# A change to a kernel

A Trainium2 kernel in raw Bass. Each change is traced through the code before it is run; then its result is given, and at the end why.

## The inputs

From the reference program:

~~~python
D_MODEL = 1024
BATCH = 1
SEQ = 512
DEPTH = 2
CHUNK = 64
Q_BLOCK = 128
MEM_LEN = 256
MLA_HEADS = 8
QK_NOPE_DIM = 64
QK_ROPE_DIM = 32
V_HEAD_DIM = 64
Q_LORA_RANK = 256
KV_LORA_RANK = 256
MLA_WIDTH = MLA_HEADS * V_HEAD_DIM
CONV_WIDTH = D_MODEL - MLA_WIDTH
CONV_TAPS = 31
IN_COLS = Q_LORA_RANK + KV_LORA_RANK + QK_ROPE_DIM + 2 * CONV_WIDTH
XA_HEADS = 4
XA_HEAD_DIM = D_MODEL // XA_HEADS
FFN_HIDDEN = ((8 * D_MODEL + 3 * 256 - 1) // (3 * 256)) * 256
ALPHA = (2.0 * DEPTH) ** 0.25
BETA = (8.0 * DEPTH) ** -0.25
ROPE_BASE = 10000.0
LN_EPS = 1e-5
RMS_EPS = 1e-6
DEPTH_2 = 1
HEAD_DIM = 64
ATTN_PAIRS = ((128, 1), (512, 4), (2048, 16))
ATTN_GROUPS = 3
ATTN_HEADS_PER_GROUP = 8
ATTN_BLOCK = 64
ROPE_THETA = 10000.0
RET_HEADS = 8
RET_QK_DIM = 64
RET_V_DIM = 128
RET_CHUNK = 128
MOE_GROUPS = 8
MOE_EXPERTS_PER_GROUP = 8
MOE_N_EXPERTS = MOE_GROUPS * MOE_EXPERTS_PER_GROUP
MOE_TOP_K = 2
MOE_HIDDEN = 512
MOE_BLOCK = 128
NORM_EPS = 1e-6
def setup_inputs(seed=0):
    out = dict(first_inputs(seed))
    for name, value in second_inputs(seed + 1).items():
        if name != "x":
            out[name + "_2"] = value
    return out
def setup_inputs(seed=0):
    import zlib
    import numpy as np
    out = dict(_drawn_inputs(seed))
    spreads = {}
    factors = {'mix_b_in': 4.368,
     'mla_q_norm': 8.0,
     'mla_kv_norm': 8.0,
     'conv_dw_b': 3.391,
     'conv_norm_g': 4.239,
     'conv_norm_b': 5.552,
     'norm_mix_w_2': 2.918,
     'b_branch_gate_2': 8.0,
     'ret_gn_w_2': 5.31,
     'norm_moe_w_2': 2.952,
     'moe_b_group_2': 6.906,
     'moe_b_expert_2': 7.187,
     'norm_final_w_2': 2.786}
    for name, (base, spread) in spreads.items():
        noise = np.random.default_rng([zlib.crc32(name.encode()), seed]).standard_normal(out[name].shape)
        drawn = base * np.exp(spread * noise) if base else spread * noise
        out[name] = jnp.asarray(drawn.astype(out[name].dtype))
    for name, factor in factors.items():
        out[name] = (out[name] * factor).astype(out[name].dtype)
    return out
~~~

## The kernel

This version passes the check below. Parts that the changes do not touch are left out, as marked.

~~~python
from contextlib import ExitStack, nullcontext
import numpy as np
import concourse.bass as bass
from concourse import mybir
F32 = mybir.dt.float32
F32R = mybir.dt.float32r
I32 = mybir.dt.int32
BF16 = mybir.dt.bfloat16
F16 = mybir.dt.float16
ALU = mybir.AluOpType
ACT = mybir.ActivationFunctionType
AX = mybir.AxisListType
P = 128
S = 512
NT = S // P
D = 1024
KD = D // P
DEPTH = 2
BANK = 512
MEM = 256
MT = MEM // P
HEADS, NOPE, ROPE, VDIM = 8, 64, 32, 64
# ... lines 23 to 26 left out
TAPS = 31
PAD = TAPS - 1
XH = 4
XHD = D // XH
# ... lines 31 to 36 left out
AH, AHD, NG = 8, 64, 3
DIL = 4
WINDOWS = ((128, 1), (512, 4), (2048, 16))
RH, RQK, RV = 8, 64, 128
GROUPS, PER_GROUP = 8, 8
EXPERTS = GROUPS * PER_GROUP
EH = 512
CAP = 64
# ... lines 45 to 49 left out
FAR = 1024.0
VCOLS = NG * P
PC_LAYER = 1 + 2 * CT + 4 + CT * TAPS + 3 * CT
PC_KR, PC_UA, PC_UG, PC_QN, PC_W = 0, 1, 1 + CT, 1 + 2 * CT, 5 + 2 * CT
# ... lines 54 to 65 left out
    def then_inc(self, semaphore, by):
        return self
class Lane:
# ... lines 69 to 73 left out
    def wait_ge(self, semaphore, value):
        if value and self.seen.get(semaphore, 0) < value:
            self.seen[semaphore] = value
            if self.engine is not None:
                self.engine.wait_ge(self.net.handles[semaphore], value)
    def tick(self, *mark):
        semaphore = f"{self.stage}_{self.name}_done"
        self.count += 1
        self.latest = (semaphore, self.count)
        self.net.note(mark, self.latest)
        return self.net.handles.get(semaphore), 1
    def lands(self, semaphore, *mark):
        self.net.landed[semaphore] = self.net.landed.get(semaphore, 0) + 16
        self.net.note(mark, (semaphore, self.net.landed[semaphore]))
        return self.net.handles.get(semaphore), 16
# ... lines 89 to 92 left out
    def matmul(self, *a, **k):
        return self.engine.matmul(*a, **k) if self.engine is not None else Nothing()
    def transpose(self, *a, **k):
        return self.engine.transpose(*a, **k) if self.engine is not None else Nothing()
    def activation(self, *a, **k):
        return self.engine.activation(*a, **k) if self.engine is not None else Nothing()
# ... lines 99 to 102 left out
    def tensor_tensor(self, *a, **k):
        return self.engine.tensor_tensor(*a, **k) if self.engine is not None else Nothing()
    def scalar_tensor_tensor(self, *a, **k):
        return self.engine.scalar_tensor_tensor(*a, **k) if self.engine is not None else Nothing()
    def tensor_tensor_reduce(self, *a, **k):
        return self.engine.tensor_tensor_reduce(*a, **k) if self.engine is not None else Nothing()
    def tensor_tensor_scan(self, *a, **k):
        return self.engine.tensor_tensor_scan(*a, **k) if self.engine is not None else Nothing()
# ... lines 111 to 120 left out
    def dma_start(self, *a, **k):
        return self.engine.dma_start(*a, **k) if self.engine is not None else Nothing()
# ... lines 123 to 128 left out
class Banks:
    def __init__(self, net):
        self.net, self.free = net, [(n, None) for n in range(8)]
    def take(self, e, *product):
        n, mark = self.free.pop(0)
# ... lines 134 to 139 left out
class Net:
# ... lines 141 to 153 left out
    def at(self, *mark):
        return self.marks.get(mark, (None, 0)) if self.counting else self.marks[mark]
    def bank(self, *product):
        return self.psum[self.bank_of[product]] if product in self.bank_of or not self.counting else self.psum[0]
    def semaphores(self):
        for stage in STAGES:
            for lane in LANES:
                if any(v[0] == f"{stage}_{lane}_done" for v in self.marks.values()):
                    self.semaphore(f"{stage}_{lane}_done")
        for name in self.landed:
            self.semaphore(name)
    def semaphore(self, name):
# ... lines 166 to 169 left out
        at = (self.nc.sbuf_base + 31) // 32 * 32
# ... lines 171 to 174 left out
    def rounded(self, x):
        return bass.AP(self.twins[x.tensor.name], x.offset, x.ap)
    def carve_from(self, offset):
        self.taken = offset
    def carve(self, name, *free, parts=P, dt=F32, twin=False):
        n = int(np.prod(free))
        words = -(-(n if dt in (F32, I32) else (n + 1) // 2) // 8) * 8
        at = self.work_at + 4 * self.taken
        self.taken += words
        assert self.taken <= WORK, self.taken / 256
        t = self.nc.alloc_sbuf_tensor_at(name, [parts, n], dt, offset=at)
        if twin:
            self.twins[t.name] = self.nc.alloc_sbuf_tensor_at(f"{name}_rounded", [parts, n], F32R, offset=at)
        v = t[:, :]
        if len(free) == 2:
            v = v.rearrange("p (a b) -> p a b", a=free[0])
        if len(free) == 3:
            v = v.rearrange("p (a b c) -> p a b c", a=free[0], b=free[1])
        if len(free) == 4:
            v = v.rearrange("p (a b c d) -> p a b c d", a=free[0], b=free[1], c=free[2])
        return v
    def memory(self):
# ... lines 197 to 218 left out
        self.xT = self.sb_twin("xT", [P, KD, S])
# ... lines 220 to 223 left out
        carve, carve_from = self.carve, self.carve_from
# ... lines 225 to 300 left out
        self.ks = [carve(f"ks{j}", NG, S) for j in range(2)]
# ... lines 302 to 343 left out
        self.mT = carve("mT", KD, S, twin=True)
        carve_from(merge_tail)
        self.mT_low = carve("mT_low", KD, S, twin=True)
        self.merge_gates = [carve(f"merge_gates{j}", S) for j in range(4)]
        assert self.taken <= XT_LOW_AT
        W = GROUPS + EXPERTS
        carve_from(ret_at)
        self.hn_low, self.hn_high = carve("hn_low", NT, D, twin=True), carve("hn_high", NT, D, twin=True)
# ... lines 352 to 358 stand in the diff
        self.down8, self.iota64 = carve("down8", 8), carve("iota64", EXPERTS)
        self.logits = carve("logits", NT, W)
# ... lines 361 to 364 left out
        self.extra, self.ends = (carve(n, EXPERTS) for n in ("extra", "ends"))
        self.first_local = carve("first_local", NT, 2)
# ... lines 367 to 373 left out
        self.chosen = [carve(f"chosen{j}", NT, 2, CAP, twin=True) for j in range(2)]
# ... lines 375 to 382 left out
        self.rank, self.wide = (carve(n, NT, EXPERTS) for n in ("rank", "wide"))
# ... lines 384 to 390 stand in the diff
        self.xeT = [carve(f"xeT{j}", KD, 2, CAP) for j in range(2)]
# ... lines 392 to 451 left out
        for half in range(2):
# ... lines 453 to 455 left out
        for half in range(2):
# ... lines 457 to 463 left out
        for half in range(2):
# ... lines 465 to 497 left out
    def load_piece(self, e, n):
        name, slot, marks = self.slots[n]
        w = self.plan[n][1]
        for mark in marks:
            e.wait_ge(*self.at(*mark))
        if n == self.up_pieces[EXPERTS - 1]["moe_w3_2"][0]:
            rows = KD // 2
# ... lines 505 to 509 left out
    def load_first_reused(self, e, n):
        halves = []
        for piece in (n, n + 1):
            name, _, marks = self.slots[piece]
            to, w, rows = self.expert_piece(piece), self.plan[piece][1], self.piece_rows(piece) // 2
            halves.append((piece, f"piece_{name}_landed", marks, to, w, rows))
        e.wait_ge(*self.at("half_used", 0))
        for piece, landed, _, to, w, rows in halves:
            e.dma_start(to[:, 0:rows, :], w[:, 0:rows, :]).then_inc(*e.lands(landed, "half_landed", piece))
        for piece, landed, marks, to, w, rows in halves:
# ... lines 520 to 523 left out
        before = -1 if n == self.early else self.split_rank[n] - 3
# ... lines 525 to 566 left out
    def product(self, e, out, lhs, rhs, kt, first=True, last=True):
        for k in range(kt):
# ... lines 569 to 574 left out
            for n, (x, y) in enumerate(terms):
                ins = e.matmul(out, x, y, start=(first and k == 0 and n == 0),
                               stop=(last and k == kt - 1 and n == len(terms) - 1))
        return ins
    def transposes(self, e, bank, blocks, width=P, lo=0):
        for j, block in enumerate(blocks):
            ins = e.transpose(bank[:, j * width:(j + 1) * width], block, self.ident[lo:lo + width, lo:lo + width])
# ... lines 582 to 585 left out
        at = slice(half * S // 2, (half + 1) * S // 2)
        return lambda k: (self.xT[:, k, at], self.xT_low[:, k, at])
    def two_by_halves_pe(self, e, n, banks, key, marks):
        for half in range(2):
            for c in range(2):
# ... lines 591 to 594 left out
                ins = self.product(e, banks[c][:, half * S // 2:(half + 1) * S // 2], self.piece_cols(n, c * P, P),
# ... lines 596 to 607 left out
    def open_transposes(self, e, bank, blocks):
        for j, block in enumerate(blocks):
            ins = e.matmul(bank[:, j * P:(j + 1) * P], block, self.ident[:, :], is_transpose=True, start=(j == 0),
# ... lines 611 to 620 left out
    def rows_to_T_act(self, e, key, i, dst, parts=(0, 4)):
        for b in parts:
            src = self.bank(key, i, b)[:, :].rearrange("p (j c) -> p j c", j=4)
            e.wait_ge(*self.at(key, "turned", i, b))
            self.high_of(e, dst[:, b:b + 4, i * P:(i + 1) * P], src).then_inc(*e.tick(key, "high", i, b))
    def rows_to_T_dve(self, e, key, i, dst, low, parts=(0, 4)):
        for b in parts:
            src = self.bank(key, i, b)[:, :].rearrange("p (j c) -> p j c", j=4)
# ... lines 629 to 666 left out
    def out_tile_pe(self, e, key, kt, lhs, lhs_ready, half, k0, n, i):
        rows = self.piece_rows(n)
        last = k0 + rows == kt
        bank = self.psum[self.bank_of[key, half, i]] if k0 else self.banks.take(e, key, half, i)
# ... lines 671 to 673 left out
        self.product(e, bank[:, :], lambda k: lhs(k0 + k, i), self.piece_cols(n, 0, BANK), rows,
                     first=(k0 == 0), last=last).then_inc(*e.tick(key, "sum", half, i, k0))
# ... lines 676 to 680 left out
        for half in range(2):
# ... lines 682 to 711 left out
    def project_out_dve(self, e, key, label, kt, scale, normed, x_from, after=None, begun=0, late=0):
        pieces = 2 * len(range(0, kt, SLOT // BANK))
        first = max(pieces // 2, 3 if normed else 0)
# ... lines 715 to 757 left out
        for name, dst, src in (("pos", self.pos_i, a["positions"][0].partition_broadcast(P)),
                               ("freq", self.freq, a["c_freq"]), ("cols", self.cols[:, :], a["cols"]),
                               ("swap_q", self.swap_q[:, :], a["c_swap_q"]), ("mask_q", self.mask_q, a["c_mask_q"])):
# ... lines 761 to 849 left out
        bank = self.banks.take(e, "q_turn", layer, g)
# ... lines 851 to 857 left out
        bank = self.banks.take(e, "q_swap", layer, g)
# ... lines 859 to 863 left out
        bank = self.banks.take(e, "q", layer, h // 2)
# ... lines 865 to 868 left out
        bank = self.banks.take(e, "k", layer, h // 2)
# ... lines 870 to 885 left out
        rows = slice(h % 2 * NOPE, (h % 2 + 1) * NOPE)
# ... lines 887 to 898 left out
        rows = slice(h % 4 * ROPE, (h % 4 + 1) * ROPE)
# ... lines 900 to 915 left out
        l, banks, at = layer, self.banks, self.at
# ... lines 917 to 961 left out
        bank = banks.take(e, "kr_swap", l)
# ... lines 963 to 1035 left out
        bank = self.banks.take(e, "zT", layer, i)
# ... lines 1037 to 1098 left out
        l, at = layer, self.at
# ... lines 1100 to 1188 left out
        l, at = layer, self.at
# ... lines 1190 to 1276 left out
        bank = self.bank("zT", layer, i)
# ... lines 1278 to 1317 left out
        l, banks, at = layer, self.banks, self.at
# ... lines 1319 to 1397 left out
        l, at, a = layer, self.at, self.a
# ... lines 1399 to 1442 left out
        l, at = layer, self.at
# ... lines 1444 to 1535 left out
        for half in range(2):
# ... lines 1537 to 1590 left out
        l, at, a = layer, self.at, self.a
# ... lines 1592 to 1625 left out
        l, at = layer, self.at
# ... lines 1627 to 1669 left out
        for mark in ready:
# ... lines 1671 to 1695 left out
        bank = self.bank("a_qk", pair, n)
# ... lines 1697 to 1713 left out
        half, part, label = n // 4, n % 2, "retention gate"
# ... lines 1715 to 1748 left out
        bank, x = self.banks.take(e, "a_v", pair, n), self.x_tile(n)
# ... lines 1750 to 1762 left out
        half, label = n // 4, "retention gate"
# ... lines 1764 to 1864 left out
        bank = self.banks.take(e, "apT", n, 2)
# ... lines 1866 to 1870 left out
        bank = self.banks.take(e, "ay", pair) if r == 0 else self.bank("ay", pair)
# ... lines 1872 to 1887 left out
        a, at = self.a, self.at
# ... lines 1889 to 1918 left out
        at = 4 * ((2 * n + hh) % 4)
# ... lines 1920 to 1979 left out
        for half in range(2):
# ... lines 1981 to 1996 left out
        bank = self.banks.take(e, "rs", h, j)
# ... lines 1998 to 2005 left out
        banks, at = self.banks, self.at
# ... lines 2007 to 2036 left out
        bank = self.banks.take(e, label, c4)
# ... lines 2038 to 2048 left out
        for name, dst, src in (("ahead", self.ahead, a["c_ahead"]), ("behind", self.behind, a["c_behind"]),
                               ("cos", self.cos_r, a["c_cos_a"]),
                               ("sin", self.sin_r, a["c_sin_a"]),
                               ("decays", self.root[:, 0:2, :], a["decays"].partition_broadcast(P))):
            e.dma_start(dst, src).then_inc(*e.lands("side_loads", "r_tables", name))
        self.load_norm(e, "ret_norm", a["ret_gn_w_2"][0], None, "ffn1b", "normed", NT - 1)
    def retention_act(self, e):
        e.begin("retention")
        at = self.at
# ... lines 2058 to 2074 left out
        for half in range(2):
# ... lines 2076 to 2084 left out
        for half in range(2):
# ... lines 2086 to 2094 left out
        for h in range(RH):
# ... lines 2096 to 2098 left out
            for i in range(NT):
                dst = self.head_rows(i, h)
# ... lines 2101 to 2141 left out
        at = (NT - 1 - j) * P
# ... lines 2143 to 2148 left out
    def retention_dve(self, e):
        e.begin("retention")
        at = self.at
# ... lines 2152 to 2191 left out
        for half in range(2):
            rows = self.y_ret[half]
# ... lines 2194 to 2205 left out
        for h in range(RH):
# ... lines 2207 to 2224 left out
            for i in range(NT):
                dst = self.head_rows(i, h)
# ... lines 2227 to 2232 left out
    def retention_pool(self, e):
        e.begin("retention")
        e.dma_start(self.slot_table.rearrange("(b c) o -> b (c o)", c=CAP),
                    self.a["c_no_row"].rearrange("(b c) o -> b (c o)", c=CAP)).then_inc(*e.lands("no_rows", "no_rows"))
# ... lines 2237 to 2252 left out
    def merge_pe(self, e):
        e.begin("merge")
        banks, at = self.banks, self.at
        y_of = {"attention": (lambda k: (self.y_attT[:, k, :], self.y_attT_low[k]), NT, [("ay_split", pair) for pair in range(4)]),
                "retention": (lambda k: (self.y_retT[:, k, :], self.y_retT_low[:, k, :]), KD, self.x_marks("y_retT"))}
        for c0, branch in self.merge_groups():
# ... lines 2259 to 2271 left out
            for c in (c0, c0 + 1):
                bank = banks.take(e, "m_branch", branch, c)
                e.wait_ge(*self.piece_ready(n))
                for mark in ready:
                    e.wait_ge(*at(*mark))
# ... lines 2277 to 2290 left out
        at = self.at
# ... lines 2292 to 2315 left out
        at = self.at
# ... lines 2317 to 2340 left out
                self.hn_split_dve(e, 0)
        self.project_out_dve(e, "merge_out", "mixer out", KD, 1.0, False, lambda i: ("ffn1b", "normed", i), normed)
# ... lines 2343 to 2373 stand in the diff
            ins = e.transpose(bank[:, 0:P], self.ident[:, :], self.ident[:, :])
        ins.then_inc(*e.tick("pe", key))
        self.banks.give((key,), "pe", key)
# ... lines 2377 to 2383 stand in the diff
    def rows_to_T_pe_f32(self, e, i):
        for b in (0, 4):
            bank = self.banks.take(e, "hnT", i, b)
            e.wait_ge(*self.at("moe_norm", "rms", i))
            self.transposes(e, bank, [self.hn_low[:, i, (b + j) * P:(b + j + 1) * P] for j in range(4)]).then_inc(
                *e.tick("pe", "hnT", i, b))
            self.banks.give(("hnT", i, b), "hnT", i, b)
    def router_act(self, e):
        e.begin("router")
        a, at = self.a, self.at
        e.wait_ge(*at("m_sum", KD - 1))
        for name, dst, src in (("tri", self.tri, a["c_tri"]),
                               ("w", self.router_w, a["router_w"].rearrange("(p t) n -> p t n", p=P)),
                               ("b", self.router_b, a["router_b"].partition_broadcast(P)),
# ... lines 2398 to 2406 stand in the diff
        self.hn_turned_act(e, NT - 1)
# ... lines 2408 to 2410 left out
    def hn_split_dve(self, e, i):
        e.wait_ge(*self.at("pe", "hnT", i, 4))
        e.wait_ge(*self.at("hn_high", i))
        self.low_of(e, self.hn_low[:, i, :], self.hn_low[:, i, :], self.hn_high[:, i, :]).then_inc(*e.tick("hn_split", i))
    def hn_turned_act(self, e, i):
        for b in (0, 4):
            e.wait_ge(*self.at("pe", "hnT", i, b))
            e.activation(self.xT[:, b:b + 4, i * P:(i + 1) * P],
                         self.bank("hnT", i, b)[:, :].rearrange("p (j c) -> p j c", j=4), ACT.Copy).then_inc(
                *e.tick("hnT", i, b))
    def router_pool(self, e):
# ... lines 2422 to 2424 left out
        e.memset(self.ones, 1.0).then_inc(*e.tick("ones"))
        for i in range(NT):
            self.root_pool(e, i, 1, "moe_norm", i)
    def first_best(self, e, out, scores, best):
# ... lines 2429 to 2433 left out
        e.tensor_tensor(self.t8, scores, best.unsqueeze(2).broadcast_to([P, NT, 8]), ALU.is_equal).then_inc(*e.tick())
# ... lines 2435 to 2439 left out
        e.tensor_tensor(out, down, top.unsqueeze(2).broadcast_to([P, NT, 8]), ALU.is_equal).then_inc(*e.tick())
    def row(self, x, n):
        return x.unsqueeze(1).broadcast_to([P, NT, n])
    def router_dve(self, e):
        e.begin("router")
        at = self.at
        W = GROUPS + EXPERTS
        logits, oh_g, ohs, wide = self.logits, self.oh_g, self.ohs, self.wide
        gmax, m1, m2 = self.v4[0], self.v4[3], self.v4[4]
        e.wait_ge(*at("router_tables", "iota"))
        e.tensor_copy(self.spread_room(self.slot_order), self.spread(self.iota64)).then_inc(*e.tick())
        e.wait_ge(*e.own())
        e.tensor_scalar(self.from_far, self.slot_order, -1.0, FAR, ALU.mult, ALU.add).then_inc(*e.tick())
        for i in range(1, NT):
            self.hn_split_dve(e, i)
        e.wait_ge(*at("pe", "router"))
        e.tensor_tensor(logits, self.bank("router")[:, 0:NT * W].rearrange("p (i w) -> p i w", i=NT),
                        self.row(self.router_b, W), ALU.add).then_inc(*e.tick("logits"))
        self.first_best(e, oh_g, logits[:, :, 0:GROUPS], gmax)
        e.wait_ge(*e.own())
        e.tensor_tensor(wide.rearrange("p i (e g) -> p i e g", e=PER_GROUP),
                        logits[:, :, GROUPS:].rearrange("p i (g e) -> p i e g", g=GROUPS),
                        oh_g.unsqueeze(2).broadcast_to([P, NT, PER_GROUP, GROUPS]), ALU.mult).then_inc(*e.tick())
# ... lines 2463 to 2469 left out
        self.first_best(e, ohs[1], s8, m2)
# ... lines 2471 to 2477 stand in the diff
        ranks = self.bank("rank")[:, 0:NT * EXPERTS].rearrange("p (i e) -> p i e", i=NT)
        e.scalar_tensor_tensor(out=self.first_local, in0=self.both[:, :, 0:2], scalar=FAR, in1=ranks[:, :, 0:2],
                               op0=ALU.mult, op1=ALU.subtract).then_inc(*e.tick("first_local"))
        e.wait_ge(*e.own())
        self.chosen_dve(e, 0, self.first_local)
        e.scalar_tensor_tensor(out=self.local.rearrange("p i e -> p (i e)"), in0=self.both.rearrange("p i e -> p (i e)"),
                               scalar=FAR, in1=self.bank("rank")[:, 0:NT * EXPERTS], op0=ALU.mult,
                               op1=ALU.subtract).then_inc(*e.tick("local"))
    def spread(self, slots):
        return slots.rearrange("p (a d b) -> p d b a", a=4, d=2)
    def spread_room(self, columns):
        return columns.rearrange("p (d b a) -> p d b a", d=2, b=8)
    def ranked_dve(self, e):
        rank, gmax, m1, m2, d_ = self.rank, self.v4[0], self.v4[3], self.v4[4], self.v4[5]
        e.tensor_tensor(self.g8, self.logits[:, :, 0:GROUPS], gmax.unsqueeze(2).broadcast_to([P, NT, 8]),
                        ALU.subtract).then_inc(*e.tick("g8"))
        e.tensor_tensor(d_, m2, m1, ALU.subtract).then_inc(*e.tick("apart"))
        e.tensor_copy(rank.rearrange("p i e -> p (i e)"), self.bank("rank")[:, 0:NT * EXPERTS]).then_inc(
            *e.tick("rank_copied"))
    def counts_dve(self, e):
        at = self.at
        ends, extra = self.ends, self.extra
        count = self.bank("count")[:, 0:EXPERTS]
        e.wait_ge(*at("pe", "count"))
        e.tensor_scalar(extra, count, float(CAP), None, ALU.is_gt).then_inc(*e.tick())
        for m in range(2, S // CAP):
            e.wait_ge(*e.own())
# ... lines 2505 to 2511 stand in the diff
        e.wait_ge(*e.own())
        e.tensor_tensor(self.e15, ends.unsqueeze(1).broadcast_to([P, MORE, EXPERTS]),
                        self.iota64[:, 0:MORE].unsqueeze(2).broadcast_to([P, MORE, EXPERTS]), ALU.is_le).then_inc(*e.tick())
        e.wait_ge(*e.own())
        e.tensor_reduce(self.more_f[:, 0:MORE], self.e15, AX.X, ALU.add).then_inc(*e.tick())
        e.wait_ge(*e.own())
        e.tensor_scalar(self.more_f[:, 0:MORE], self.more_f[:, 0:MORE], float(EXPERTS - 1), None, ALU.min).then_inc(*e.tick())
        e.wait_ge(*e.own())
        e.tensor_copy(self.more_f[:, MORE:MORE + 1], ends[:, EXPERTS - 1:EXPERTS]).then_inc(*e.tick())
        e.wait_ge(*e.own())
        e.tensor_copy(self.more_i, self.more_f).then_inc(*e.tick("more"))
    def gates_dve(self, e):
        at = self.at
# ... lines 2525 to 2542 left out
    def picks_dve(self, e, n):
        pick = self.picks[n]
        e.wait_ge(*e.own())
        e.tensor_tensor(pick.rearrange("p i (g e) -> p i g e", g=GROUPS),
                        self.oh_g.unsqueeze(3).broadcast_to([P, NT, GROUPS, PER_GROUP]),
                        self.ohs[n].unsqueeze(2).broadcast_to([P, NT, GROUPS, PER_GROUP]), ALU.mult).then_inc(*e.tick())
        self.picked_dve(e, self.v4[7 + 2 * n], n, self.rank)
        self.picked_dve(e, self.v4[8 + 2 * n], n, self.row(self.iota64, EXPERTS))
    def slots_dve(self, e, n):
        rk, ex, bg, fl = self.v4[7 + 2 * n], self.v4[8 + 2 * n], self.v4[11], self.v4[12]
        self.picked_dve(e, bg, n, self.row(self.begins, EXPERTS))
        e.wait_ge(*e.own())
        e.tensor_scalar(fl, rk, float(CAP), None, ALU.is_ge).then_inc(*e.tick())
        e.wait_ge(*e.own())
        e.scalar_tensor_tensor(out=bg, in0=bg, scalar=float(EXPERTS - 1), in1=ex, op0=ALU.add,
                               op1=ALU.subtract).then_inc(*e.tick())
        e.wait_ge(*e.own())
        e.tensor_tensor(bg, bg, fl, ALU.mult).then_inc(*e.tick())
        e.wait_ge(*e.own())
        e.tensor_tensor(bg, bg, ex, ALU.add).then_inc(*e.tick())
        e.wait_ge(*e.own())
        e.scalar_tensor_tensor(out=self.slot_f[n], in0=bg, scalar=float(CAP), in1=rk, op0=ALU.mult,
# ... lines 2565 to 2578 stand in the diff
                                   start=(i == 0 and part == 0), stop=(i == NT - 1 and part == 1))
            ins.then_inc(*e.tick("pe", "rows", q, half))
            self.banks.give(("rows", q, half), "rows", q, half)
    def rows_T_pe(self, e, q):
        for half in range(2):
            bank = self.banks.take(e, "xeT", q, half)
            e.wait_ge(*self.at("rows", q, half))
            self.transposes(e, bank, [self.rows[:, half * BANK + j * P:half * BANK + (j + 1) * P] for j in range(4)]
                            ).then_inc(*e.tick("pe", "xeT", q, half))
            self.banks.give(("xeT", q, half), "xeT", q, half)
    def hidden_pe(self, e, n, wg, wu):
        self.banks.take(e, "hidden", n)
        for half in range(2):
# ... lines 2592 to 2597 left out
    def hidden_sum_pe(self, e, n, wg, wu, ks):
        bank, x = self.bank("hidden", n), self.xeT[n // 2 % 2]
        for k in ks:
            for part, w in ((0, wg), (1, wu)):
                ins = e.matmul(bank[part * CAP:(part + 1) * CAP, :], x[:, k, n % 2, :], w(k),
                               start=(k == 0), stop=(k == KD - 1))
        if ks[-1] < KD - 1:
            return ins.then_inc(*e.tick())
        ins.then_inc(*e.tick("pe", "hidden", n))
        self.banks.give(("hidden", n), "hidden", n)
    def hidden_T_pe(self, e, n):
        bank = self.banks.take(e, "ehidT", n)
        e.wait_ge(*self.at("hidden", n))
        self.transposes(e, bank, [self.hids[n % 2][:, j * P:(j + 1) * P] for j in range(EH // P)], CAP, CAP).then_inc(
            *e.tick("pe", "ehidT", n))
        self.banks.give(("ehidT", n), "ehidT", n)
    def out_pe(self, e, n, wd):
        bank, hT = self.banks.take(e, "out", n), self.ehidT[n % 2]
        e.wait_ge(*self.at("ehidT", n))
        for k in range(EH // P):
            for half in range(2):
                ins = e.matmul(bank[half * CAP:(half + 1) * CAP, :], hT[:, k, :],
                               wd[:, k, half * BANK:(half + 1) * BANK], start=(k == 0), stop=(k == EH // P - 1))
        ins.then_inc(*e.tick("pe", "out", n))
# ... lines 2622 to 2624 left out
    def upper(self, pieces):
        views = [self.expert_piece(p) for p in pieces]
        rows = KD // len(views)
        return lambda k: views[k // rows][:, k % rows, :]
    def experts_pe(self, e):
# ... lines 2630 to 2633 left out
        p01, p2h0, h12, memory = self.pair_slots
# ... lines 2635 to 2640 left out
        self.add_slot("12", h12, high[1], high[2])
        self.add_slot("xT", self.xT[:, :, :].rearrange("p k s -> p (k s)"), ("pe", "router"))
# ... lines 2643 to 2667 stand in the diff
        self.upper_pe(e, last - 1)
        self.last_upper_pe(e, last)
        self.lower_pe(e, last - 1)
        self.hidden_T_pe(e, last)
        self.lower_pe(e, last)
# ... lines 2673 to 2676 left out
        for half in range(2):
# ... lines 2678 to 2686 left out
    def slot_index_pe(self, e):
        bank = self.banks.take(e, "slot_index")
        e.wait_ge(*self.at("slot_rows"))
        e.transpose(bank[:, 0:BLOCKS], self.slot_rows.rearrange("b h c -> b (h c)"), self.ident[0:BLOCKS, 0:BLOCKS]).then_inc(
            *e.tick("pe", "slot_index"))
        self.banks.give(("slot_index",), "slot_index")
    def upper_pe(self, e, ex):
        gate, up = self.up_pieces[ex]["moe_w1_2"], self.up_pieces[ex]["moe_w3_2"]
        for piece in gate + up:
            e.wait_ge(*self.at("landed", piece))
        self.hidden_pe(e, ex, self.upper(gate), self.upper(up))
        for piece in gate + up:
            self.release(e, piece)
    def lower_pe(self, e, ex):
        d = self.down_pieces[ex]
# ... lines 2702 to 2709 stand in the diff
    def silu_act(self, e, n):
        e.wait_ge(*self.at("pe", "hidden", n))
        if n >= 2:
            e.wait_ge(*self.at("hidden", n - 2))
        e.activation(self.silus[n % 2], self.bank("hidden", n)[0:CAP, :], ACT.Silu).then_inc(*e.tick("e_silu", n))
    def hidden_T_act(self, e, n):
        e.wait_ge(*self.at("pe", "ehidT", n))
        e.activation(self.ehidT[n % 2].rearrange("p a b -> p (a b)"), self.bank("ehidT", n)[:, 0:4 * CAP],
                     ACT.Copy).then_inc(*e.tick("ehidT", n))
    def out_act(self, e, n):
        e.wait_ge(*self.at("pe", "out", n))
        if n >= OUTS:
            e.wait_ge(*self.at("stored", n - OUTS))
        else:
            e.wait_ge(*self.at("slots", 1))
        e.activation(self.outs[n % OUTS], self.bank("out", n)[:, :], ACT.Copy).then_inc(*e.tick("out", n))
    def out_pool(self, e, n, semaphore):
# ... lines 2727 to 2729 left out
        e.indirect_dma_start(out=self.y_rows[:, :], in_=self.outs[n % OUTS], in_offset=None,
                             out_offset=bass.IndirectOffsetOnAxis(ap=self.slot_index[:, n:n + 1], axis=0),
                             bounds_check=2 * 2 * S - 1, oob_is_err=False).then_inc(
            *e.lands(f"{semaphore}{n % OUTS}", "stored", n))
    def experts_pool(self, e):
        e.begin("experts")
        e.wait_ge(*self.at("no_rows"))
        e.wait_ge(*self.at("router_tables", "iota"))
# ... lines 2738 to 2744 left out
        for at in range(2 * NT):
# ... lines 2746 to 2755 left out
        e.activation(self.v4[5], self.v4[5], ACT.Exp).then_inc(*e.tick("apart_exp"))
    def experts_act(self, e):
# ... lines 2758 to 2776 stand in the diff
        self.silu_act(e, last - 1)
        self.hidden_T_act(e, last - 1)
        self.silu_act(e, last)
        self.hidden_T_act(e, last)
        self.out_act(e, last - 1)
        self.out_act(e, last)
    def rows_T_dve(self, e, q):
        for half in range(2):
            e.wait_ge(*self.at("pe", "xeT", q, half))
            e.tensor_copy(self.xeT[q % 2][:, 4 * half:4 * half + 4, :, :].rearrange("p a b c -> p (a b c)"),
                          self.bank("xeT", q, half)[:, :]).then_inc(*e.tick("xeT", q, half))
    def hidden_dve(self, e, n):
        e.wait_ge(*self.at("e_silu", n))
        if n >= 2:
            e.wait_ge(*self.at("pe", "ehidT", n - 2))
        out = self.hids[n % 2].rearrange("p (t a) -> p t a", t=EH // P)
        silu, up = (v.rearrange("p (a t) -> p t a", t=EH // P)
                    for v in (self.silus[n % 2], self.bank("hidden", n)[CAP:2 * CAP, :]))
        e.tensor_tensor(out, silu, up, ALU.mult).then_inc(
            *e.tick("hidden", n))
    def slot_index_dve(self, e):
        e.wait_ge(*self.at("slot_table"))
        for half in range(2):
            e.tensor_scalar(self.spread_room(self.slot_rows[:, half, :]), self.spread(self.slots_in), float(half), None,
                            ALU.add).then_inc(*(e.tick("slot_rows") if half else e.tick()))
        e.wait_ge(*self.at("pe", "slot_index"))
# ... lines 2803 to 2831 stand in the diff
        for j in range(MORE):
            n = EXPERTS + j
            if j % 2 == 0:
                self.gather_pe(e, n // 2)
                self.rows_T_pe(e, n // 2)
# ... lines 2837 to 2849 left out
    def more_dve(self, e):
        e.begin("more")
        for j in range(MORE):
            n = EXPERTS + j
            if j % 2 == 0:
                self.more_chosen_dve(e, n)
                self.rows_T_dve(e, n // 2)
            self.hidden_dve(e, n)
    def chosen_dve(self, e, q, local):
        for i in range(NT):
# ... lines 2860 to 2866 stand in the diff
        for n in (first, first + 1):
            base = float(n * CAP)
            for i in range(NT):
                ch, tmp = self.chosen[q % 2][:, i, n - first, :], self.e15[:, i, 0:CAP]
                e.wait_ge(*e.own())
                e.tensor_scalar(self.rounded(ch), self.slot_order, base, self.slot_f[0][:, i:i + 1], ALU.add,
                                ALU.is_equal).then_inc(*e.tick())
                e.wait_ge(*e.own())
# ... lines 2875 to 2881 stand in the diff
            self.out_pool(e, EXPERTS + j, "more_sent")
    def more_sp(self, e):
        for j in range(MORE):
            for n, (view, name) in enumerate(zip(self.more_views, ("moe_w1_2", "moe_w3_2", "moe_w2_2"))):
# ... lines 2886 to 2892 left out
                src = w[bass.ds(ex, 1), :, :].rearrange("o (p t) n -> p (o t) n", p=P)
                e.dma_start(view, src).then_inc(
# ... lines 2895 to 2897 left out
        before, latest = dict(e.seen), e.latest
# ... lines 2899 to 2906 left out
    def combine_act(self, e):
        e.begin("combine")
        e.wait_ge(*self.at("pe", "rows", EXPERTS // 2 - 1, 1))
# ... lines 2910 to 3047 left out
        for lo, half in blocks:
# ... lines 3049 to 3135 left out
~~~

## The check

Each version is built for the chip and then run in the instruction-level simulator with its race detector on. The run must end, and the outputs must be finite and agree with the reference within bounds. A version can fail by a data race, a semaphore race, a deadlock, NaN or inf, wrong values, a read of memory that it has not written, or a refusal by the build. The simulator fills memory that was never written with NaN and refuses most reads of bytes that still belong to an earlier tile. The race detector takes semaphore waits and drains, with what follows from them, as order. Queue order serves between TensorE's matmuls and transposes, except in the row-tile case below; on another engine it does not order a compute instruction's write after an earlier compute instruction's read, whatever the distance. It also counts as data races, when nothing orders them, two engines on one PSUM bank and 32-partition quadrant, reads included; two matmuls from different row tiles of one tiling mode into one bank and quadrant; and two Pool instructions in which different Q7 cores both read or both write the same 16 partitions, the cores being counted from each operand's start partition. A wait on an engine's compute instruction covers its earlier compute instructions. Most reads of SBUF or PSUM bytes last written under another tensor's name are refused, padding included.

## Change 1, to the kernel above

~~~diff
--- before.py
+++ after.py
@@ -352,7 +352,7 @@
         rows_at = self.taken
         assert rows_at == merge_tail
         carve_from(merge_tail + KD * S)
-        self.tri, self.ones = carve("tri", P), carve("ones", P)
+        self.tri, self.ones = (carve(n, P, twin=True) for n in ("tri", "ones"))
         router_at = self.taken
         self.router_w = carve("router_w", KD, W)
         self.router_b = carve("router_b", W)
@@ -384,7 +384,7 @@
         carve_from(0)
         self.outs = [carve(f"outs{j}", BANK) for j in range(OUTS - 1)]
         self.ehidT = [carve(f"ehidT{j}", EH // P, CAP) for j in range(2)]
-        self.both, self.local = (carve(n, NT, EXPERTS) for n in ("both", "local"))
+        self.both, self.local = carve("both", NT, EXPERTS, twin=True), carve("local", NT, EXPERTS)
         assert self.taken <= SLOT
         carve_from(rows_at)
         self.rows = carve("rows", D)
@@ -2343,31 +2343,39 @@
     def router_pe(self, e):
         e.begin("router")
         banks, at = self.banks, self.at
-        W = GROUPS + EXPERTS
         bank = banks.take(e, "router")
         e.wait_ge(*at("router_tables", "iota"))
         for i in range(NT):
             if i % 2 == 0:
                 self.rows_to_T_pe_f32(e, 2 + i // 2)
-            for b in (0, 4):
-                e.wait_ge(*at("hnT", i, b))
-            for k in range(KD):
-                ins = e.matmul(bank[:, i * W:(i + 1) * W], self.xT[:, k, i * P:(i + 1) * P], self.router_w[:, k, :],
-                               start=(k == 0), stop=(k == KD - 1))
-            ins.then_inc(*(e.tick("pe", "router") if i == NT - 1 else e.tick()))
+            if i != 2:
+                self.logits_pe(e, bank, i, range(KD))
+            if i == 1:
+                self.logits_pe(e, bank, 2, range(KD // 4))
+            if i == 2:
+                self.logits_pe(e, bank, 2, range(KD // 4, KD))
         banks.give(("router",), "logits")
         self.keep_busy_pe(e, "busy_routing", 50)
         bank = banks.take(e, "rank")
         e.wait_ge(*at("both"))
-        e.wait_ge(*at("ones"))
-        both = self.both.rearrange("p i e -> p (i e)")
-        e.matmul(bank[:, 0:NT * EXPERTS], self.tri, both, start=True, stop=False).then_inc(*e.tick())
+        e.wait_ge(*at("counting_units", "tri"))
+        e.wait_ge(*at("counting_units", "ones"))
+        both, ones = self.rounded(self.both.rearrange("p i e -> p (i e)")), self.rounded(self.ones)
+        e.matmul(bank[:, 0:NT * EXPERTS], self.rounded(self.tri), both, start=True, stop=False).then_inc(*e.tick())
         for n in range(1, NT):
-            ins = e.matmul(bank[:, n * EXPERTS:NT * EXPERTS], self.ones, both[:, 0:(NT - n) * EXPERTS], start=False,
+            ins = e.matmul(bank[:, n * EXPERTS:NT * EXPERTS], ones, both[:, 0:(NT - n) * EXPERTS], start=False,
                            stop=(n == NT - 1))
         ins.then_inc(*e.tick("pe", "rank"))
         banks.give(("rank",), "rank_copied")
-        self.keep_busy_pe(e, "busy_ranked", 12)
+        self.count_pe(e)
+    def logits_pe(self, e, bank, i, ks):
+        W = GROUPS + EXPERTS
+        for b in (0, 4):
+            e.wait_ge(*self.at("hnT", i, b))
+        for k in ks:
+            ins = e.matmul(bank[:, i * W:(i + 1) * W], self.xT[:, k, i * P:(i + 1) * P], self.router_w[:, k, :],
+                           start=(k == 0), stop=(k == KD - 1))
+        ins.then_inc(*(e.tick("pe", "router") if (i, ks[-1]) == (NT - 1, KD - 1) else e.tick()))
     def keep_busy_pe(self, e, key, count):
         bank = self.banks.take(e, key)
         for _ in range(count):
@@ -2377,7 +2385,7 @@
     def count_pe(self, e):
         bank = self.banks.take(e, "count")
         for j in range(NT):
-            ins = e.matmul(bank[:, 0:EXPERTS], self.ones, self.both[:, j, :], start=(j == 0),
+            ins = e.matmul(bank[:, 0:EXPERTS], self.rounded(self.ones), self.rounded(self.both[:, j, :]), start=(j == 0),
                            stop=(j == NT - 1))
         ins.then_inc(*e.tick("pe", "count"))
         self.banks.give(("count",), "counted")
@@ -2398,9 +2406,13 @@
                                ("down", self.down8, a["c_down8"].partition_broadcast(P)),
                                ("assign", self.assign, a["c_assign"]),
                                ("iota", self.iota64, a["c_iota64"].partition_broadcast(P))):
-            e.dma_start(dst, src).then_inc(*e.lands("side_loads", "router_tables", name))
+            e.dma_start(dst, src).then_inc(*e.lands("units_load" if name == "tri" else "side_loads", "router_tables", name))
         for i in range(NT):
             self.square_act(e, i, self.hn_high[:, i, :], "moe_norm", ("merge_out", "added", 1, i))
+            if i == 0:
+                for name, units, mark in (("tri", self.tri, ("router_tables", "tri")), ("ones", self.ones, ("ones",))):
+                    e.wait_ge(*at(*mark))
+                    e.activation(self.rounded(units), units, ACT.Copy).then_inc(*e.tick("counting_units", name))
             if i:
                 self.hn_turned_act(e, i - 1)
                 self.hn_high_act(e, i - 1)
@@ -2471,7 +2483,7 @@
         e.wait_ge(*e.own())
         e.tensor_tensor(self.t8, ohs[0], ohs[1], ALU.add).then_inc(*e.tick())
         e.wait_ge(*e.own())
-        e.tensor_tensor(self.both.rearrange("p i (g e) -> p i g e", g=GROUPS),
+        e.tensor_tensor(self.rounded(self.both.rearrange("p i (g e) -> p i g e", g=GROUPS)),
                         oh_g.unsqueeze(3).broadcast_to([P, NT, GROUPS, PER_GROUP]),
                         self.t8.unsqueeze(2).broadcast_to([P, NT, GROUPS, PER_GROUP]), ALU.mult).then_inc(*e.tick("both"))
         e.wait_ge(*at("pe", "rank"))
@@ -2505,7 +2517,7 @@
             e.scalar_tensor_tensor(out=extra, in0=count, scalar=float(m * CAP), in1=extra, op0=ALU.is_gt,
                                    op1=ALU.add).then_inc(*(e.tick("counted") if m == S // CAP - 1 else e.tick()))
         e.wait_ge(*e.own())
-        e.wait_ge(*at("ones"))
+        e.wait_ge(*at("counting_units", "ones"))
         e.tensor_tensor_scan(ends, self.ones[:, 0:EXPERTS], extra, 0.0, ALU.mult, ALU.add).then_inc(*e.tick())
         e.wait_ge(*e.own())
         e.tensor_tensor(self.begins, ends, extra, ALU.subtract).then_inc(*e.tick())
@@ -2565,14 +2577,14 @@
                                op1=ALU.add).then_inc(*e.tick())
         e.wait_ge(*e.own())
         e.tensor_copy(self.slot_i[n], self.slot_f[n]).then_inc(*e.tick("slots", n))
-    def gather_pe(self, e, q):
+    def gather_pe(self, e, q, halves=(0, 1)):
         ch = self.chosen[q % 2]
-        for half in range(2):
+        for half in halves:
             bank = self.banks.take(e, "rows", q, half)
-            e.wait_ge(*self.at("chosen", q))
             for i in range(NT):
                 e.wait_ge(*self.at("hn_split", i))
             for i in range(NT):
+                e.wait_ge(*self.at("chosen", q, i))
                 for part, hn in enumerate((self.hn_high, self.hn_low)):
                     ins = e.matmul(bank[:, :], self.rounded(ch[:, i, :, :].rearrange("p a c -> p (a c)")),
                                    self.rounded(hn[:, i, half * BANK:(half + 1) * BANK]),
@@ -2643,25 +2655,30 @@
         assert len(self.slots) == self.dense + FIRST_PIECES
         self.gather_pe(e, 0)
         self.rows_T_pe(e, 0)
-        self.count_pe(e)
         self.upper_pe(e, 0)
         self.upper_pe(e, 1)
         self.hidden_T_pe(e, 0)
+        self.gather_pe(e, 1)
         self.lower_pe(e, 0)
-        self.gather_pe(e, 1)
+        self.hidden_T_pe(e, 1)
         self.rows_T_pe(e, 1)
-        self.hidden_T_pe(e, 1)
         self.lower_pe(e, 1)
-        for n in range(3, EXPERTS - 1):
-            if n % 2 == 0:
-                self.gather_pe(e, n // 2)
+        self.upper_pe(e, 2)
+        self.gather_pe(e, 2, (0,))
+        self.hidden_T_pe(e, 2)
+        self.gather_pe(e, 2, (1,))
+        self.lower_pe(e, 2)
+        self.slot_index_pe(e)
+        self.upper_pe(e, 3)
+        self.rows_T_pe(e, 2)
+        self.hidden_T_pe(e, 3)
+        for n in range(5, EXPERTS - 1):
             self.upper_pe(e, n - 1)
             if n % 2 == 0:
                 self.rows_T_pe(e, n // 2)
-            if n == 5:
-                self.slot_index_pe(e)
-            if n > 3:
-                self.lower_pe(e, n - 2)
+            self.lower_pe(e, n - 2)
+            if n % 2:
+                self.gather_pe(e, (n + 1) // 2)
             self.hidden_T_pe(e, n - 1)
         last = EXPERTS - 1
         self.lower_pe(e, last - 2)
@@ -2702,8 +2719,8 @@
         e.wait_ge(*self.at("landed", d))
         self.out_pe(e, ex, self.expert_piece(d))
         self.release(e, d)
-    def rows_act(self, e, q):
-        for half in range(2):
+    def rows_act(self, e, q, halves=(0, 1)):
+        for half in halves:
             e.wait_ge(*self.at("pe", "rows", q, half))
             e.activation(self.rows[:, half * BANK:(half + 1) * BANK], self.bank("rows", q, half)[:, :],
                          ACT.Copy).then_inc(*e.tick("rows", q, half))
@@ -2758,19 +2775,25 @@
         e.begin("experts")
         self.rows_act(e, 0)
         self.silu_act(e, 0)
+        self.silu_act(e, 1)
         self.hidden_T_act(e, 0)
-        self.silu_act(e, 1)
+        self.rows_act(e, 1)
         self.out_act(e, 0)
-        self.rows_act(e, 1)
         self.hidden_T_act(e, 1)
         self.out_act(e, 1)
         self.gates_act(e)
-        for n in range(3, EXPERTS - 1):
-            if n % 2 == 0:
-                self.rows_act(e, n // 2)
+        self.silu_act(e, 2)
+        self.rows_act(e, 2, (0,))
+        self.hidden_T_act(e, 2)
+        self.rows_act(e, 2, (1,))
+        self.out_act(e, 2)
+        self.silu_act(e, 3)
+        self.hidden_T_act(e, 3)
+        for n in range(5, EXPERTS - 1):
             self.silu_act(e, n - 1)
-            if n > 3:
-                self.out_act(e, n - 2)
+            self.out_act(e, n - 2)
+            if n % 2:
+                self.rows_act(e, (n + 1) // 2)
             self.hidden_T_act(e, n - 1)
         last = EXPERTS - 1
         self.out_act(e, last - 2)
@@ -2803,29 +2826,32 @@
         e.tensor_copy(self.slot_index, self.bank("slot_index")[:, 0:BLOCKS]).then_inc(*e.tick("slot_index"))
     def experts_dve(self, e):
         e.begin("experts")
-        for n in range(EXPERTS + 1):
-            if 0 < n < EXPERTS and n % 2 == 0:
-                e.wait_ge(*self.at("local"))
-                if n >= 4:
-                    e.wait_ge(*self.at("pe", "rows", n // 2 - 2, 1))
-                self.chosen_dve(e, n // 2, self.local[:, :, n:n + 2])
-            if n == 0:
-                self.ranked_dve(e)
-                self.picks_dve(e, 0)
-                self.picks_dve(e, 1)
-            if n >= 1:
-                self.hidden_dve(e, n - 1)
-            if n < EXPERTS and n % 2 == 0:
+        self.ranked_dve(e)
+        self.picks_dve(e, 0)
+        self.rows_T_dve(e, 0)
+        self.picks_dve(e, 1)
+        self.counts_dve(e)
+        self.slots_dve(e, 0)
+        self.hidden_dve(e, 0)
+        self.slots_dve(e, 1)
+        self.later_chosen_dve(e, 1)
+        self.hidden_dve(e, 1)
+        self.rows_T_dve(e, 1)
+        for n in range(3, EXPERTS + 1):
+            if n % 2 and n + 1 < EXPERTS:
+                self.later_chosen_dve(e, (n + 1) // 2)
+            self.hidden_dve(e, n - 1)
+            if n % 2 == 0 and n < EXPERTS:
                 self.rows_T_dve(e, n // 2)
-            if n == 0:
-                self.counts_dve(e)
-                self.slots_dve(e, 0)
-            if n == 1:
-                self.slots_dve(e, 1)
-            if n == 4:
+            if n == 3:
                 self.slot_index_dve(e)
             if n == 5:
                 self.gates_dve(e)
+    def later_chosen_dve(self, e, q):
+        e.wait_ge(*self.at("local"))
+        if q >= 2:
+            e.wait_ge(*self.at("pe", "rows", q - 2, 1))
+        self.chosen_dve(e, q, self.local[:, :, 2 * q:2 * q + 2])
     def more_pe(self, e):
         e.begin("more")
         views = self.more_views
@@ -2860,7 +2886,7 @@
             e.tensor_tensor(self.rounded(self.chosen[q % 2][:, i, :, :]),
                             self.from_far.unsqueeze(1).broadcast_to([P, 2, CAP]),
                             local[:, i, :].unsqueeze(2).broadcast_to([P, 2, CAP]),
-                            ALU.is_equal).then_inc(*(e.tick("chosen", q) if i == NT - 1 else e.tick()))
+                            ALU.is_equal).then_inc(*e.tick("chosen", q, i))
     def more_chosen_dve(self, e, first):
         q = first // 2
         e.wait_ge(*self.at("pe", "rows", q - 2, 1))
@@ -2875,7 +2901,7 @@
                 e.tensor_scalar(tmp, self.slot_order, base, self.slot_f[1][:, i:i + 1], ALU.add, ALU.is_equal).then_inc(*e.tick())
                 e.wait_ge(*e.own())
                 e.tensor_tensor(self.rounded(ch), self.rounded(ch).bitcast(F32), tmp, ALU.add).then_inc(
-                    *(e.tick("chosen", q) if (n, i) == (first + 1, NT - 1) else e.tick()))
+                    *(e.tick("chosen", q, i) if n == first + 1 else e.tick()))
     def more_pool(self, e):
         e.begin("more")
         for j in range(MORE):
~~~

### Trace

1. Hunks in order.
- `tri`, `ones` gain F32R twins at the same offsets (`twin=True`).
- `both` gains a twin; `local` does not.
- `router_pe`: tile 2's logits are split into k 0..1 and k 2..7; the rank matmuls read rounded `tri`, `ones`, `both`; `busy_ranked` goes; `count_pe` moves here.
- `count_pe` reads rounded operands.
- `router_act`: the tri DMA moves to semaphore `units_load`; two in-place ACT copies write rounded `tri` and `ones`.
- `router_dve`: the product writes `rounded(both)`.
- `counts_dve`: waits for `counting_units, ones`.
- `gather_pe`, `rows_act`: a `halves` argument, and `chosen` marks per i.
- `experts_pe`, `experts_act`, `experts_dve`: reordered; `later_chosen_dve` is new.
- `chosen_dve`, `more_chosen_dve`: tick per i.

2. Does splitting tile 2 break accumulation? PE order: transposes of tile 2, logits 0, logits 1, logits 2 with k=0,1; transposes of tile 3; logits 2 with k=2..7; logits 3. All logits go to the router bank, tile 2 in columns 144..215. `start=(k == 0)` clears written bits over the bank, and the next start there is tile 3's, after tile 2's k=7. The transposes of tile 3 use banks from `take`. The Trainium skill says a matmul without the first flag adds where the bit is set, so the split sum is whole. The final mark is `(i, ks[-1]) == (3, 7)`, met once. Closed.

3. Does the split deadlock? PE waits for `hnT, 2` before turning tile 3. ACT issues `square_act(3)` and then `hn_turned_act(2)`, which needs only tile 2's transposes, already issued at i=0. Tile 3's copy comes after the ACT loop. No cycle.

4. `units_load`: a single DMA, value 16, noted as `("router_tables", "tri")`. The other tables still count on `side_loads`, and the value for `iota` is recounted by `lands`. ACT waits for tri and for Pool's `memset(self.ones, 1.0)`, then copies. Lines before that memset are left out. PE waits for both `counting_units` marks before the rank product. Ordered.

5. F32R legality: stationary and moving operands are both `rounded`, and `rounded` keeps offset and pattern. `tri` and `ones` are rewritten by ACT under `tri_rounded` and `ones_rounded`, `both` by DVE under `both_rounded`. The PE reads therefore meet matching names. `ones` is 1 and `both` is a product of indicators, so rounding costs no value there. Closed.

6. Who else reads `both`? After the change, the last write is `e.tensor_tensor(self.rounded(self.both.rearrange(...)), ...)`. Its output tensor is `both_rounded`, allocated separately by `alloc_sbuf_tensor_at(f"{name}_rounded", ...)`. Once `pe, rank` is met, DVE runs `in0=self.both[:, :, 0:2]` for `first_local`. That operand is `both`, not the twin. Nothing in the printed code writes those bytes under `both` any more: the only printed writer moved to the twin. Then `in0=self.both.rearrange("p i e -> p (i e)")` for `local` reads all 256 words per partition under `both`.

7. Could twins count as one tensor? The check refuses most reads of bytes last written under another tensor's name, and these are two handles with two names over one address. The kernel itself reads rounded data back on DVE as `self.rounded(ch).bitcast(F32)` in `more_chosen_dve`, which keeps the twin's name and changes only the type; a plain `ch` would otherwise have done. The router likewise writes plain `self.xT` in `hn_turned_act` and reads plain `self.xT`. The bodies of `high_of` and `low_of` are left out and settle nothing. The reads in step 6 have no such bitcast, so they meet the refusal.

8. `ones` has the same fault later. `counts_dve` now waits for `counting_units, ones`, then runs `e.tensor_tensor_scan(ends, self.ones[:, 0:EXPERTS], extra, ...)`. The bytes were last written by ACT under `ones_rounded`. The new wait orders the read after exactly the write that changes the name. The ordering is sound; the name is not.

9. Moving `count_pe`: with eight banks in FIFO order, rank and count are followed by rows 0 (two), xeT 0 (two), hidden 0, hidden 1, then ehidT 0 and rows (1,0). If these start on a full rotation, ehidT 0 needs `rank_copied` and rows (1,0) needs `counted`. DVE reaches `counted` after `rows_T_dve(0)`, which needs only PE work already issued. No cycle is seen there.

10. First trips of the experts. PE: upper 0, upper 1, ehidT 0, gather 1, out 0, ehidT 1, rows_T 1, out 1. ACT: silu 0, silu 1, ehidT 0, rows 1, out 0, ehidT 1, out 1. DVE: hidden 0, slots 1, chosen 1, hidden 1, rows_T 1. `out_act` 0 needs `slots, 1`, which DVE ends before chosen 1. `gather_pe` 1 needs chosen 1, whose prerequisites are done. The orders agree.

11. Then slot index: DVE at n=3 makes chosen 2, hidden 2, then slot rows; PE does gather 2 in halves around ehidT 2, lower 2, then `slot_index_pe`. Half 0 of `rows` is written only after `pe, rows, 2, 0`, a PE tick later than rows_T 1. Middle trip n=7: upper 6, lower 5, gather 4, ehidT 6; rows_T 3 came at n=6, so `rows` is free. Last: n=61 gathers 31, n=62 turns it. `chosen[q % 2]` waits for `pe, rows, q-2, 1`, the last reader. Per-i chosen waits cover i=0..3 for each half. Closed.

12. Ranking: the plain read of `both` in `first_local` is met first, on every schedule, since it lies on DVE's path before chosen 0; the scan over `ones` would follow. No race or cycle was found ahead of it. The forecast is a refused read of bytes that belong to another tensor; the residual doubt is whether the simulator treats the same-address twins as distinct.

Verdict before the run: it reads memory that it has not written, or goes out of bounds (chance of passing: 22 in 100).

### Result

The version read memory that it had not written, or went out of bounds.

~~~text
RuntimeError: Attempt to read data for sbuf tensor both_258 (id: 235) accessed memory that's potentially conflicting with
  - both_rounded_259 (line 187, 
~~~

## Trying a fix

Step 6 found it. The tensor read is `both_258` (id 235), the plain name in `first_local`; the conflicting owner is `both_rounded_259`, whose line 187 is the twin's allocation in `carve`. The message is cut after that number. Step 8's scan over `ones` has the same slip.

~~~diff
--- before.py
+++ after.py
@@ -2489,9 +2489,10 @@
         e.wait_ge(*at("pe", "rank"))
         ranks = self.bank("rank")[:, 0:NT * EXPERTS].rearrange("p (i e) -> p i e", i=NT)
-        e.scalar_tensor_tensor(out=self.first_local, in0=self.both[:, :, 0:2], scalar=FAR, in1=ranks[:, :, 0:2],
+        e.scalar_tensor_tensor(out=self.first_local, in0=self.rounded(self.both[:, :, 0:2]).bitcast(F32), scalar=FAR, in1=ranks[:, :, 0:2],
                                op0=ALU.mult, op1=ALU.subtract).then_inc(*e.tick("first_local"))
         e.wait_ge(*e.own())
         self.chosen_dve(e, 0, self.first_local)
-        e.scalar_tensor_tensor(out=self.local.rearrange("p i e -> p (i e)"), in0=self.both.rearrange("p i e -> p (i e)"),
+        e.scalar_tensor_tensor(out=self.local.rearrange("p i e -> p (i e)"),
+                               in0=self.rounded(self.both.rearrange("p i e -> p (i e)")).bitcast(F32),
                                scalar=FAR, in1=self.bank("rank")[:, 0:NT * EXPERTS], op0=ALU.mult,
                                op1=ALU.subtract).then_inc(*e.tick("local"))
@@ -2519,5 +2520,6 @@
         e.wait_ge(*e.own())
         e.wait_ge(*at("counting_units", "ones"))
-        e.tensor_tensor_scan(ends, self.ones[:, 0:EXPERTS], extra, 0.0, ALU.mult, ALU.add).then_inc(*e.tick())
+        e.tensor_tensor_scan(ends, self.rounded(self.ones[:, 0:EXPERTS]).bitcast(F32), extra, 0.0, ALU.mult,
+                             ALU.add).then_inc(*e.tick())
         e.wait_ge(*e.own())
         e.tensor_tensor(self.begins, ends, extra, ALU.subtract).then_inc(*e.tick())
~~~

All three printed DVE reads now go through the twin that last wrote the bytes, with the same offset and pattern, and see them as F32, as `more_chosen_dve` already does. No allocation, tick or wait changes. What remains is a plain read of `both`, `tri` or `ones` in a left-out line, or a race or a cycle in the reordered experts that the early refusal hid. Neither shows in the printed lines, so a pass is likely. Chance of passing: 82 in 100.

The patched version passed the check.

The pass confirms that, read through the twins, the three printed DVE reads are accepted, and that no other refusal, race or cycle stopped the simulated run; the patched version was not run on a chip. The program reads the same bytes at the same point as before, so the patch satisfies the naming rule and quiets the check. It gives up no overlap and no part of the change. The hunk for `ones` was not tested alone.

## Why change 1 failed

The rule is the check's: most reads of bytes last written under another tensor's name are refused, even where both names share `offset=at`, and the DVE read of `both` was one of them. Before the change `both` and `ones` had no twin, so writer and readers shared one name. By the code only the checker objects: the same bytes, holding 0 or 1, are read after the write, and the waits stand in both versions. No chip run shows it.

The trace in hindsight. The forecast before the first run was right. Step 6 decided it, with step 7 naming the `bitcast(F32)` idiom that the patched version uses. Recounted: W is 72, so tile 2 takes columns 144..215; `both` has 4 × 64 = 256 words; eight bank takes from rank to hidden 1 precede ehidT 0.

The patched version keeps the split logits, the reordered experts and the per-tile marks, so its pass bears out steps 2, 3 and 9 to 11 for the simulator. The refusal settles step 12's doubt: same-address twins count as distinct tensors.

Step 8's reading under the old name is gone from the patched version too; failing on it alone was not run. Step 9 rests partly on the left-out bodies of `take` and `give`, and step 4 on unprinted lines before the memset.

To carry over. When a change gives a buffer a same-address twin and moves its last write to the twin's name, check every later read under the old name, on every engine, including those in functions the diff barely touches.
